# A change to a kernel

A Trainium2 kernel in raw Bass. Each change is traced through the code before it is run; then its result is given, and at the end why.

## The inputs

From the reference program:

~~~python
D_MODEL = 1024
BATCH = 1
SEQ = 1024
DEPTH = 2
DEC_BATCH = 1
DEC_SEQ = 32
PAST_LEN = 1024
CHUNK = 64
Q_BLOCK = 128
HEAD_DIM = 64
FOX_HEADS = 6
FOX_W = FOX_HEADS * HEAD_DIM
SWA_HEADS = 6
SWA_KV_HEADS = 2
SWA_GROUP = SWA_HEADS // SWA_KV_HEADS
SWA_W = SWA_HEADS * HEAD_DIM
SWA_KV_W = SWA_KV_HEADS * HEAD_DIM
WINDOW = 128
WINDOW_CHUNKS = WINDOW // CHUNK
MLA_HEADS = 4
MLA_Q_LORA = 256
MLA_KV_LORA = 128
MLA_NOPE = 64
MLA_ROPE = 32
MLA_V = 64
MLA_QK = MLA_NOPE + MLA_ROPE
MLA_W = MLA_HEADS * MLA_V
ROPE_BASE = 10000.0
MIX_W = FOX_W + SWA_W + MLA_W
D_FF = 2816
CONV_W = 3
EPS = 1e-6
NEG_INF = -1e30
IN_SIZES = (FOX_W, FOX_W, FOX_W, FOX_HEADS, SWA_W, SWA_KV_W, SWA_KV_W, MLA_Q_LORA, MLA_KV_LORA, MLA_ROPE)
IN_W = sum(IN_SIZES)
IN_CUTS = tuple(int(c) for c in np.cumsum(IN_SIZES)[:-1])
kernel_name = 'hybrid_fox_swa_mla_convffn_stream_step'
~~~

The reference program's inputs, by name, type and shape:

~~~text
x_prompt: float32 [1, 1024, 1024]
x_sample: float32 [1, 32, 1024]
cache_fox_k: float32 [2, 1, 1024, 6, 64]
cache_fox_v: float32 [2, 1, 1024, 6, 64]
cache_fox_logf: float32 [2, 1, 1024, 6]
cache_swa_k: float32 [2, 1, 128, 2, 64]
cache_swa_v: float32 [2, 1, 128, 2, 64]
cache_mla_ckv: float32 [2, 1, 1024, 128]
cache_mla_krope: float32 [2, 1, 1024, 32]
state_ffn_conv: float32 [2, 1, 2, 2816]
g_norm1: float32 [2, 1024]
w_in: float32 [2, 1024, 2214]
b_fox_f: float32 [2, 6]
g_fox_q: float32 [2, 64]
g_fox_k: float32 [2, 64]
g_swa_q: float32 [2, 64]
g_swa_k: float32 [2, 64]
swa_sinks: float32 [2, 6]
g_mla_cq: float32 [2, 256]
g_mla_ckv: float32 [2, 128]
w_mla_uq: float32 [2, 256, 384]
w_mla_ukv: float32 [2, 128, 512]
g_mla_q: float32 [2, 96]
g_mla_k: float32 [2, 96]
g_mix_out: float32 [2, 1024]
w_out: float32 [2, 1024, 1024]
g_norm2: float32 [2, 1024]
w_ffn_up: float32 [2, 1024, 5632]
w_ffn_conv: float32 [2, 3, 2816]
b_ffn_conv: float32 [2, 2816]
w_ffn_down: float32 [2, 2816, 1024]
~~~

## The kernel

This version passes the check below. Parts that the changes do not touch are left out, as marked.

~~~python
import itertools
import math
from contextlib import ExitStack, contextmanager
import numpy as np
import concourse.bass as bass
from concourse import mybir
F32 = mybir.dt.float32
F32R = mybir.dt.float32r
ACT = mybir.ActivationFunctionType
ALU = mybir.AluOpType
AX = mybir.AxisListType.X
P = 128
# ... lines 13 to 17 left out
TOK = SEQ + DEC
DC = D // P
QT = SEQ // P
# ... lines 21 to 23 left out
HD = 64
FOXH, SWAH, SWAKV, MLAH = 6, 6, 2, 4
# ... lines 26 to 47 left out
    def __init__(self, eng, sem, base=0):
        self.eng, self.sem, self.base, self.n = eng, sem, base, 0
# ... lines 50 to 59 left out
def bcast(ap, shape, *axes):
    for a in axes:
        ap = ap.unsqueeze(a)
    return ap.broadcast_to(shape)
C_ID, C_TRI, C_ONE, C_MFOX, C_MMLA, C_COS = 0, 128, 256, 384, 512, 640
# ... lines 65 to 71 left out
def const_table():
# ... lines 73 to 80 left out
    inv = (np.float32(10000.0) ** (-np.arange(half, dtype=np.float32) / np.float32(half))).astype(np.float32)
# ... lines 82 to 104 left out
class Places:
# ... lines 106 to 114 left out
    XT, Y = LO, LO
    END = LO + 33792
    ROW_OF_PROJ = 4 * IN_W
# ... lines 118 to 130 left out
class Rows:
    def __init__(self, k, lay):
        self.k, self.lay = k, lay
        sem = k.sems["vec"]
        self.rows_in, self.scaled = sem["r"], sem["d"]
# ... lines 136 to 138 left out
    def load(self, sp):
        k, lay = self.k, self.lay
        for at, src in self.free:
            sp.dma_start(k.row[:, at:at + src.shape[1]], src[lay].partition_broadcast(P)).then_inc(self.rows_in, 16)
    def scale(self, dve):
        row = self.k.row
# ... lines 145 to 147 left out
        last.then_inc(self.scaled, 1)
        dve.wait_ge(self.scaled, 1)
        mq = row[:, R_MQ:R_MQ + MQK]
        dve.tensor_tensor(mq, mq, row[:, R_MK:R_MK + MQK], ALU.mult).then_inc(self.scaled, 1)
class Load:
    def __init__(self, nc, k, places, bank):
        self.k, self.bank = k, bank
        sem = k.sems["tok"]
# ... lines 156 to 159 left out
        row = places.ROW_OF_PROJ
# ... lines 161 to 188 left out
    def turn_vectors(self, pe, l):
        ident = self.k.const[:, C_ID:C_ID + P]
# ... lines 191 to 195 left out
        pe.transpose(self.bank[:, 7, (2 * l + 1) * P:(2 * l + 1) * P + self.rest], self.vst[0:self.rest, 2 * l + 1, :],
                     ident[0:self.rest, 0:self.rest]).then_inc(self.vec_turned, 1)
    def turn(self, pe, t):
        n, ident = self.rows(t), self.k.const[:, C_ID:C_ID + P]
# ... lines 200 to 216 left out
    def scalar(self, act, t):
# ... lines 218 to 220 left out
        act.activation(self.hi[:, :, at], self.gx[:, :, at], ACT.Copy).then_inc(self.hi_done, 1)
# ... lines 222 to 243 left out
    def vector_root(self, dve, t):
        k = self.k
        dve.wait_ge(self.rooted, t + 1)
        dve.reciprocal(k.rs1[:, t:t + 1], k.rs1[:, t:t + 1]).then_inc(self.inverted, 1)
# ... lines 248 to 255 left out
    def scale_ready(self, act, t):
        act.wait_ge(self.inverted, t + 1)
        act.wait_ge(self.tile_moved[t], 32)
class MixedNorm:
    GROUPS, EARLY = 2, 6
# ... lines 261 to 269 left out
        sem = k.sems["mix"]
# ... lines 271 to 317 left out
    def scalar(self, act, n):
        if 0 <= n < self.PIECES:
            c, at = self.piece(n)
            act.wait_ge(self.normed, self.pieces0 + n + 1)
            act.activation(self.hi[:, c, at], self.y[:, c, at], ACT.Copy).then_inc(self.hi_done, 1)
    lowered = 0
    def pool_upto(self, pool, upto):
        for n in range(self.lowered, min(upto, self.PIECES)):
            c, at = self.piece(n)
            pool.wait_ge(self.hi_done, self.pieces0 + n + 1)
            if n:
                pool.wait_ge(self.lo_done, self.pieces0 + n)
            pool.tensor_tensor(self.lo[:, c, at], self.y[:, c, at], self.hi[:, c, at].bitcast(F32), ALU.subtract)\
                .then_inc(self.lo_done, 1)
            self.lowered = n + 1
            if n < QT:
                v, inverse = self.keys
                pool.wait_ge(self.lo_done, self.pieces0 + n + 1)
                pool.tensor_tensor(v[:, n], v[:, n], bcast(inverse[:, n, :], [P, MLAH, MQK], 2), ALU.mult)\
                    .then_inc(self.keys_done, 1)
                pool.wait_ge(self.keys_done, QT * self.lay + n + 1)
    def last_pieces(self):
        return [(n, t, self.EARLY + c) for n, (t, c) in enumerate(itertools.product(range(NT), range(2)))]
    def last_scalar(self, act, bank):
# ... lines 342 to 351 left out
        for n, t, c in self.last_pieces():
            act.wait_ge(self.normed, self.last0 + n + 1)
            act.activation(self.hi[:, c, self.cols(t)], self.y[:, c, self.cols(t)], ACT.Copy).then_inc(self.hi_done, 1)
# ... lines 355 to 390 left out
class ProjectIn:
# ... lines 392 to 394 left out
        self.k, self.lay, self.bank, self.proj, self.beside, self.rows = k, lay, bank, proj, beside, rows
        S = places.SLOT
# ... lines 397 to 400 left out
        sem = k.sems["win"]
# ... lines 402 to 405 left out
    def steps(self, eng, body, first=0):
# ... lines 407 to 432 left out
    def split(self, act, step):
        i, b = divmod(step, 2)
        act.wait_ge(self.raw_in[b], 16 * i + 16)
        act.activation(self.whi[b][:, :, :], self.raw[b][:, :, :], ACT.Copy).then_inc(self.hi_done[b], 1)
# ... lines 437 to 462 left out
        k, per, NB, bank = self.k, self.per, self.NB, self.bank
# ... lines 464 to 490 left out
        self.ld = load
# ... lines 492 to 508 left out
def first_layer_in(nc, k, places, proj, prep):
    with nc.psum_tensor("bank_a", [P, 8, 512], F32) as bank:
        prep.use(bank[:, 3:5, :])
        rows, ld = Rows(k, 0), Load(nc, k, places, bank)
        pin = ProjectIn(nc, k, 0, places, bank, proj, prep, rows)
        front = FrontOfFirst(ld)
        with nc.Block() as block:
            @block.sync
            def _(sp):
                sp.dma_start(k.const[:, :], k.consts).then_inc(ld.const_in, 16)
# ... lines 519 to 539 left out
            def _(dve):
# ... lines 541 to 546 left out
                dve.wait_ge(ld.lo_done, TT)
                pin.vector_samples(dve)
                rows.scale(dve)
                dve.wait_ge(ld.tile_moved[QT], 32)
# ... lines 551 to 557 left out
class FrontOfNext:
# ... lines 559 to 562 left out
    def __init__(self, k, bank, tail, ffn):
        self.k, self.bank, self.tail, self.ffn = k, bank, tail, ffn
        sem = k.sems["next"]
        self.summed, self.rooted, self.inverted = sem["sum"], sem["rt"], sem["iv"]
# ... lines 567 to 576 left out
    def scalar_tile(self, act, t):
# ... lines 578 to 585 left out
        act.wait_ge(self.inverted, 1)
    def vector(self, dve):
# ... lines 588 to 590 left out
        dve.reciprocal(k.rs1[0:DEC, QT:TT], k.rs1[0:DEC, QT:TT]).then_inc(self.inverted, 1)
class Prepare:
# ... lines 593 to 601 left out
    def __init__(self, nc, k, lay, places, proj):
        self.k, self.lay, self.proj = k, lay, proj
        small = [places.SMALL]
        def T(n, shape):
            at = small[0]
            small[0] = at + 4 * math.prod(shape[1:])
            assert small[0] <= places.LOW
            return places.at(f"{n}_{lay}", shape, at)
# ... lines 610 to 616 left out
        sem = k.sems["fox"]
        self.cached, self.stored, self.act_steps, self.dve_steps = (sem[n] for n in ("cl", "st", "act", "dve"))
# ... lines 619 to 623 left out
    def load_store(self, sp, columns_ready):
# ... lines 625 to 634 left out
        sp.wait_ge(self.dve_steps, self.LATENTS)
# ... lines 636 to 640 left out
        sp.wait_ge(self.dve_steps, self.LOGF)
        out(k.fox_logf_p[lay, 0].rearrange("(t p) h -> p t h", p=P), lf[:, 0:QT])
        out(k.fox_logf_s[lay, 0], lf[0:DEC, QT])
        sp.wait_ge(self.dve_steps, self.FOX_K)
# ... lines 645 to 648 left out
    def scalar_latents(self, act):
        own = Steps(act, self.act_steps)
        eps = self.k.const[:, C_EPS:C_EPS + 1]
        act.wait_ge(self.dve_steps, self.LAT_SUMS)
# ... lines 653 to 655 left out
    def scalar_fox(self, act):
        x, ax, e, u, r, lf = (self.g[:, n] for n in range(6))
        own = Steps(act, self.act_steps, 3)
        act.wait_ge(self.dve_steps, self.FOX_SUMS)
        own.after(act.activation(e, ax, ACT.Exp, scale=-1.0))
        act.wait_ge(self.dve_steps, self.ONE_PLUS)
# ... lines 662 to 665 left out
    def vector(self, dve, columns_ready):
# ... lines 667 to 693 left out
        for n, (v, w, row) in enumerate(((self.cq, QLORA, R_CQ), (self.ckv, KVLORA, R_CKV))):
# ... lines 695 to 726 left out
        for at, row in ((FOXH, R_FK), (0, R_FQ)):
            v = self.fox[:, :, at:at + FOXH]
            own.after(dve.tensor_tensor(v, v, bcast(self.ssf[:, :, at:at + FOXH], [P, TT, FOXH, HD], 3), ALU.mult))
            own.after(dve.tensor_tensor(v, v, bcast(k.row[:, row:row + HD], [P, TT, FOXH, HD], 1, 1), ALU.mult))
        assert own.n == self.FOX_Q
class SwaHeads:
    NH = SWAH + SWAKV
    SCALED = 3 * TT
    def __init__(self, nc, k, lay, s, proj):
        self.k, self.lay, self.proj = k, lay, proj
        self.sq = s.enter_context(nc.sbuf_tensor("ssq" + k.tag, [P, 2, self.NH, HD], F32))
        self.ss = s.enter_context(nc.sbuf_tensor("sss" + k.tag, [P, TT, self.NH], F32))
        self.heads = proj[:, :, O_SQ:O_SV].rearrange("p t (h d) -> p t h d", d=HD)
        sem = k.sems["swa"]
        self.pool_steps, self.summed, self.inverse_steps, self.stored = (sem[n] for n in ("p", "sum", "inv", "st"))
        self.squared = self.scaled = False
# ... lines 743 to 749 left out
    def pool_upto(self, pool, upto):
        own = Steps(pool, self.pool_steps)
        if upto >= 8 and not self.squared:
            self.squared = True
            for t in range(TT):
                if t >= 2:
                    pool.wait_ge(self.summed, t - 1)
                own.after(pool.tensor_tensor(self.sq[:, t % 2], self.heads[:, t], self.heads[:, t], ALU.mult))
        if upto >= 20 and not self.scaled:
            self.scaled = True
            own = Steps(pool, self.pool_steps, TT)
            pool.wait_ge(self.inverse_steps, 2)
            row = lambda at, n: bcast(self.k.row[:, at:at + HD], [P, n, HD], 1)
            for t in range(TT):
                v = self.heads[:, t]
                own.after(pool.tensor_tensor(v, v, bcast(self.ss[:, t], [P, self.NH, HD], 2), ALU.mult))
                own.after(pool.tensor_tensor(v[:, 0:SWAH], v[:, 0:SWAH], row(R_SQ, SWAH), ALU.mult))
                own.after(pool.tensor_tensor(v[:, SWAH:], v[:, SWAH:], row(R_SK, SWAKV), ALU.mult))
# ... lines 768 to 772 left out
    def scalar(self, act, n):
        if n == 9:
            own = Steps(act, self.inverse_steps)
            act.wait_ge(self.summed, TT)
            own.after(act.activation(self.ss[:, :, :], self.ss[:, :, :], ACT.Ln, scale=1.0 / HD,
                                     bias=self.k.const[:, C_EPS:C_EPS + 1]))
            own.after(act.activation(self.ss[:, :, :], self.ss[:, :, :], ACT.Exp, scale=-0.5))
def fox_rows(nc, k, prep, frow):
    with ExitStack() as s:
        ps = s.enter_context(nc.psum_tensor("fps" + k.tag, [P, 2, 512], F32))
        psF = s.enter_context(nc.psum_tensor("fpsF" + k.tag, [P, QT, P], F32))
        sem = k.sems["fox"]
# ... lines 785 to 787 left out
        with nc.Block() as block:
# ... lines 789 to 802 left out
            def _(act):
                act.wait_ge(f_turned, 1)
                act.activation(frow[0][:, :], psF[0:FOXH, :, :].rearrange("p t n -> p (t n)"), ACT.Copy,
# ... lines 806 to 815 left out
def attend_prompt(nc, k, kind, heads, kdim, q_of, k_of, v_of, kv_of, yT, yc, frow=None, alibi=None, beside=None, also=None,
                  gain=None):
    swa, fox, mla = (kind == n for n in ("swa", "fox", "mla"))
    pairs = heads // 2
    R = pairs * QT
    AHEAD, RQ = 3, 4
    def first(i):
        return max(i - 1, 0) if swa else 0
    units = []
    for r in range(R):
        i = r % QT
        if i + 1 - first(i) <= 4:
            units.append((r, (0, 1), True))
        else:
# ... lines 830 to 836 stand in the diff
        kT = [T("kT" + n, [96, 2, 2, SEQ], F32R) for n in ("hi", "lo")]
        NPR = 3
        pr = T("pr", [P, NPR, 2, 512])
# ... lines 840 to 845 stand in the diff
        psX = s.enter_context(nc.psum_tensor("psX" + kind + k.tag, [P, 2, 2, P], F32))
# ... lines 847 to 854 stand in the diff
            return (i + 1 - first(i)) * P
        shared = [(j, width(r)) for j, (r, es, _) in enumerate(units) if len(es) == 2]
        def shared_to(j):
            return sum(1 for n, _ in shared if n <= j)
        def next_tile(m):
            if 1 <= m <= NU and units[m - 1][2] and units[m - 1][0] + AHEAD < R:
                return units[m - 1][0] + AHEAD
        def units_to(r):
            return sum(1 for u in units if u[0] <= r)
        with nc.Block() as block:
            @block.sync
            def _(sp):
                if swa:
                    sp.dma_start(bias[:, :, :], alibi).then_inc(loaded, 16)
                if fox:
                    for p in range(pairs):
# ... lines 871 to 874 left out
                        for n in range(2):
                            if p == 0:
                                sp.wait_ge((cleared, dve_cleared)[n], 1)
# ... lines 878 to 882 left out
                    also(sp)
            @block.gpsimd
            def _(pool):
                if kdim < 96:
                    jobs = [(kT[0][64:96, 0], 0.0), (qT[0][64:96], 0.0)] + [(qT[0][64:65], 1.0)] * fox + \
                           [(kT[0][64:96, 1], 0.0), (kT[1][64:96, 1], 0.0)]
# ... lines 889 to 895 stand in the diff
                    pool.wait_ge(inverted, n + 1)
                    if n:
# ... lines 898 to 904 stand in the diff
            def _(pe):
                def turn_tile(r):
                    p, i = divmod(r, QT)
                    if r:
                        pe.wait_ge(x_lo, r)
                    for e in range(2):
                        h = 2 * p + e
                        pe.transpose(psX[0:kdim, 0, e, :], q_of(h)[:, i, :], ident)
                        last = pe.transpose(psX[0:kdim, 1, e, :], k_of(kv_of(h))[:, i, :], ident)
# ... lines 914 to 920 stand in the diff
                        pe.wait_ge(x_lo, r + 1)
                        if kdim < 96 and m == 0:
                            pe.wait_ge(cleared, 2 + fox)
                            pe.wait_ge(dve_cleared, 2)
                        if kdim < 96 and r == QT:
                            pe.wait_ge(cleared, 4 + fox)
                        if fox:
                            pe.wait_ge(row_in[p % 2], 64 * (p // 2 + 1))
                        if m >= 2:
                            pe.wait_ge(expd, m - 1)
                        f, w = first(i) * P, width(r)
                        for e in es:
                            both = len(es) == 2
                            for a in range(0, w, 512):
# ... lines 935 to 937 left out
                                for j, (x, y) in enumerate(((0, 0), (0, 1), (1, 0))):
# ... lines 939 to 942 left out
                                    last = pe.matmul(bank[:, n - P:n], k.identr[:, :],
                                                     (k.mfoxr if fox else k.mmlar)[:, :], start=False, stop=True)
                        last.then_inc(scored, 1)
                    if next_tile(m):
                        turn_tile(next_tile(m))
                    j = m - 2
# ... lines 949 to 955 stand in the diff
                        if j:
                            pe.wait_ge(t_low, j)
                            pe.wait_ge(t_high, j)
                        for n, e in enumerate(es):
                            flat = pr[:, j % NPR, n, :] if len(es) == 2 else \
                                pr[:, j % NPR].rearrange("p e n -> p (e n)")
                            for b in range(nb):
                                last = pe.transpose(psT[:, 4 * n + b, :], flat[:, b * P:(b + 1) * P], ident)
                        last.then_inc(turned, 1)
                    j = m - 3
                    if 0 <= j < NU and units[j][2]:
                        r = units[j][0]
# ... lines 968 to 977 stand in the diff
                                                 start=(b == 0), stop=(b == nb - 1))
                        last.then_inc(mixed, 1)
            @block.scalar
            def _(act):
                def high_part(r):
                    p, i = divmod(r, QT)
                    act.wait_ge(x_done, r + 1)
                    act.activation(qT[0][0:kdim, r % RQ, :, :], psX[0:kdim, 0], ACT.Copy, scale=gain if mla else 1.0)
                    act.activation(kT[0][0:kdim, p % 2, :, i * P:(i + 1) * P], psX[0:kdim, 1], ACT.Copy)\
# ... lines 987 to 993 stand in the diff
                    if 0 <= j < NU:
                        r, es, _ = units[j]
                        nb = min(4, width(r) // P)
                        act.wait_ge(turned, j + 1)
                        if r >= 2:
                            act.wait_ge(mixed, r - 1)
                        act.activation(pT[:, r % 2, es[0], 0:nb, :], psT[:, 0:nb, :], ACT.Copy).then_inc(t_low, 1)
                    if m < NU:
                        r, es, _ = units[m]
                        w = width(r) + sink
# ... lines 1004 to 1006 left out
                        for n, e in enumerate(es):
                            src, dst = psS[:, m % 2], pr[:, m % NPR]
                            if len(es) == 2:
                                src, dst = src[:, n, :], dst[:, n, :]
                            else:
                                src, dst = (v.rearrange("p e n -> p (e n)") for v in (src, dst))
# ... lines 1013 to 1024 stand in the diff
            def _(dve):
                own = Steps(dve, dve_steps)
                def low_part(r):
                    p, i = divmod(r, QT)
                    dve.wait_ge(x_hi, r + 1)
                    hi = qT[0][0:kdim, r % RQ, :, :].bitcast(F32)
                    if mla:
# ... lines 1032 to 1036 left out
                    dve.tensor_tensor(kT[1][0:kdim, p % 2, :, at], psX[0:kdim, 1],
                                      kT[0][0:kdim, p % 2, :, at].bitcast(F32), ALU.subtract).then_inc(x_lo, 1)
                if kdim < 96:
                    dve.memset(kT[1][64:96, 0].bitcast(F32), 0.0).then_inc(dve_cleared, 1)
                    dve.memset(qT[1][64:96].bitcast(F32), 0.0).then_inc(dve_cleared, 1)
                for r in range(AHEAD):
# ... lines 1043 to 1049 stand in the diff
                        ne = len(es)
                        dve.wait_ge(scored, m + 1)
                        if swa:
                            v = psS[:, m % 2, :, 0:w]
                            dve.tensor_tensor(v, v, bias[:, h:h + 2, 2 * P - w:2 * P], ALU.add)
                            own.after(dve.tensor_copy(psS[:, m % 2, :, w], k.row[:, R_SINK + h:R_SINK + h + 2]))
                        v = psS[:, m % 2, :, 0:w + sink] if ne == 2 else \
                            psS[:, m % 2].rearrange("p e n -> p (e n)")[:, 0:w]
                        dve.tensor_reduce(nmax[:, m, 0:ne], v, AX, ALU.max, negate=True).then_inc(maxed, 1)
                    j = m - 1
                    if 0 <= j < NU:
# ... lines 1061 to 1068 stand in the diff
                            v = pr[:, j % NPR].rearrange("p e n -> p (e n)")[:, 0:w]
                            dve.tensor_scalar(v, v, rtot[:, j, 0:1], None, ALU.mult).then_inc(normed, 1)
                    j = m - 2
                    if 0 <= j < NU:
                        r, es, _ = units[j]
                        nb = width(r) // P
                        dve.wait_ge(turned, j + 1)
                        if r >= 2:
                            dve.wait_ge(mixed, r - 1)
                        if len(es) == 2:
                            dve.tensor_copy(pT[:, r % 2, 1, 0:nb, :], psT[:, 4:4 + nb, :]).then_inc(t_high, 1)
                        else:
# ... lines 1081 to 1086 stand in the diff
    RB = 928
    def __init__(self, k, lay, proj):
        self.k, self.lay = k, lay
        past = lambda a, w: proj[:, 0:QT, a:a + w]
        self.kc, self.vc = past(0, FOXH * HD), past(FOXH * HD, FOXH * HD)
        self.ckc, self.krc = past(768, KVLORA), past(896, ROPE)
        sem = k.sems["cache"]
# ... lines 1094 to 1103 left out
class SampleHeads:
    PAIRS, GROUPS = 3, 2
    ROWS = [P, P // 2]
# ... lines 1107 to 1110 left out
    OLD = WIN - CHUNK
    zeros = 7
    def __init__(self, nc, k, lay, places, proj, yT, fs, caches, sem, stack, psS, psT, psO, psQ,
                 queries_out):
        self.k, self.lay, self.proj, self.yT, self.fs, self.caches = k, lay, proj, yT, fs, caches
        self.psS, self.psT, self.psO, self.psQ, self.queries_out = psS, psT, psO, psQ, queries_out
        (self.zeroed, self.q_turned, self.q_done, self.turned, self.act_out, self.dve_out, self.swa_in, self.y_done,
         self.dve_steps) = (sem[n] for n in ("z", "qt", "qd", "t", "ta", "td", "in", "y", "d"))
        self.scored, self.maxed, self.expd, self.normed, self.mixed = (sem[n] for n in ("s", "m", "e", "n", "o"))
        tag = k.tag
        T = lambda n, shape: stack.enter_context(nc.sbuf_tensor(n + tag, shape, F32))
        hole = lambda n, shape, t, col: places.in_proj(n + tag, shape, t, col)
        self.kT = T("fkT", [P, self.PAIRS, PAST + DEC])
        self.pr = [T("fpr", [P, PAST + DEC]), self.kT[:, 0, :]]
        self.rb, self.rb_new = proj[0:64, 0:QT, caches.RB:caches.RB + P], hole("frb", [64, DEC], 4, 1760)
        self.lb, self.fq = hole("flb", [64, 2 * P], 1, 1440), hole("ffq", [64, DEC], 2, 1760)
        self.pT, self.pT_new = proj[:, 0:QT, 0:2 * P], hole("fpT", [P, 2 * P], 3, 1440)
# ... lines 1128 to 1130 left out
        self.spT = [hole("spT", [P, P], 7, 1632), T("spTn", [P, P]), T("spT1", [P, 64]), T("spTn1", [P, 64])]
        self.st, self.sink = hole("sst", [P, 4, 2, 2], 5, 1760), hole("ssink", [P, 2], 5, 1776)
    def row_of(self, swa, h):
        return HD * (h // (SWAH // SWAKV)) if swa else HD * (h % 2)
# ... lines 1135 to 1140 left out
    def zero(self, pool):
        jobs = ((self.qz[0][:, :, :], 0.0), (self.qz[1][:, :, :], 0.0), (self.rb[0:32], 0.0), (self.rb[32:64], 1.0),
                (self.rb_new[0:32, :], 0.0), (self.rb_new[32:64, :], 1.0), (self.fq[32:64, :], 0.0))
        for n, (v, value) in enumerate(jobs):
# ... lines 1145 to 1147 left out
    def turn_queries(self, pe):
        proj, ident = self.proj, self.k.const[:, C_ID:C_ID + P]
        for n in range(2 * self.PAIRS):
            at = (O_FQ, O_SQ)[n // self.PAIRS] + P * (n % self.PAIRS)
            pe.transpose(self.psO[:, n * DEC:(n + 1) * DEC], proj[0:DEC, QT, at:at + P], ident[0:DEC, 0:DEC])
        pe.transpose(self.psO[0:MQK, 256:256 + P], self.k.row[:, R_MQ:R_MQ + MQK], ident).then_inc(self.q_turned, 1)
    def place_queries(self, dve):
        dve.wait_ge(self.q_turned, 1)
        dve.wait_ge(self.zeroed, self.zeros)
        dve.tensor_copy(self.k.mgain[0:MQK, 0:1], self.psO[0:MQK, 256:257])
        for swa in range(2):
            for h in range(FOXH):
                e, r, n = 64 * (h % 2), self.row_of(swa, h), self.PAIRS * swa + h // 2
                dve.tensor_copy(self.qz[swa][r:r + HD, h // 2, DEC * (h % 2):DEC * (h % 2 + 1)],
                                self.psO[e:e + HD, n * DEC:(n + 1) * DEC])
        for h in range(SWAH):
            e = DEC * (h % 4)
            last = dve.tensor_copy(self.sink[e:e + DEC, h // 4:h // 4 + 1],
                                   self.k.row[e:e + DEC, R_SINK + h:R_SINK + h + 1])
        last.then_inc(self.q_done, 1)
    def place_gates(self, dve):
# ... lines 1169 to 1171 left out
        dve.tensor_tensor(self.lb[32:64, :].rearrange("p (a n) -> p a n", n=DEC),
                          const[32:64, C_SEL:C_SEL + n].rearrange("p (a n) -> p a n", n=DEC),
                          bcast(self.fq[32:64, :], [32, self.GROUPS * 4, DEC], 1), ALU.mult).then_inc(self.q_done, 1)
# ... lines 1175 to 1182 left out
    def bank_free(self, pe, n):
        if n == self.PROBS:
            pe.wait_ge(self.queries_out, TT)
        elif n > self.PROBS:
# ... lines 1187 to 1221 left out
    def turn_swa_keys(self, pe):
        ident, old = self.k.const[:, C_ID:C_ID + P], self.OLD
# ... lines 1224 to 1226 left out
        pe.transpose(self.psT[:, 1, 0:DEC], self.proj[0:DEC, QT, O_SK:O_SV], ident[0:DEC, 0:DEC]).then_inc(self.turned, 1)
    def take_swa_keys(self, act):
        act.wait_ge(self.turned, self.SWA_KEYS + 1)
        act.activation(self.skT[:, 0:self.OLD], self.psT[:, 0, 0:self.OLD], ACT.Copy)
        act.activation(self.skT[:, self.OLD:SKEYS], self.psT[:, 1, 0:DEC], ACT.Copy).then_inc(self.act_out, 1)
    def score_fox(self, pe, g):
        R, psS = self.ROWS[g], self.psS
# ... lines 1234 to 1236 left out
        if g:
            pe.wait_ge(self.expd[0], g)
# ... lines 1239 to 1248 left out
    def score_swa(self, pe, g):
        pe.wait_ge(self.q_done, 1)
        self.taken(pe, self.PROBS, 0)
        if g:
            pe.wait_ge(self.expd[1], g)
# ... lines 1254 to 1258 left out
    def scores(self, swa, g):
        R = self.ROWS[g]
        return self.psO[0:R, 0:SKEYS] if swa else self.psS[0:R].rearrange("p a n -> p (a n)")[:, 0:PAST + DEC]
    def probs(self, swa, g):
        R = self.ROWS[g]
# ... lines 1264 to 1266 left out
    def maxima(self, dve, own, swa, g):
        R, k, v, mx = self.ROWS[g], self.k, self.scores(swa, g), self.stat(0, swa, g)
# ... lines 1269 to 1278 left out
    def exponents(self, act, swa, g):
        mx = self.stat(0, swa, g)
        act.wait_ge(self.maxed[swa], g + 1)
        last = act.activation(self.probs(swa, g), self.scores(swa, g), ACT.Exp, bias=mx,
                              accum_out=self.stat(1, swa, g))
        if swa:
            last = act.activation(self.stat(3, swa, g), mx, ACT.Exp, bias=self.sink[0:self.ROWS[g], g:g + 1])
        last.then_inc(self.expd[swa], 1)
    def normalise(self, dve, own, swa, g):
        tot, rtot, pr = self.stat(1, swa, g), self.stat(2, swa, g), self.probs(swa, g)
        dve.wait_ge(self.expd[swa], g + 1)
# ... lines 1290 to 1292 left out
        dve.tensor_scalar(pr, pr, rtot, None, ALU.mult).then_inc(self.normed[swa], 1)
    def prob_job(self, n):
        return divmod(n - self.PROBS, 4)
    def turn_probs(self, pe, n):
        g, part = self.prob_job(n)
        R = self.ROWS[g]
        ident = self.k.const[0:R, C_ID:C_ID + R]
# ... lines 1300 to 1313 left out
    def take_probs(self, eng, copy, n):
        g, part = self.prob_job(n)
        R, psT = self.ROWS[g], self.bank(n)
# ... lines 1317 to 1326 left out
    def mix_fox(self, pe, p):
        g, e = p // 2, 64 * (p % 2)
        pe.wait_ge(self.caches.v_in, 16)
        pe.wait_ge(self.expd[0], self.GROUPS)
# ... lines 1331 to 1348 left out
    def place_pair(self, dve, swa, p):
        dve.wait_ge(self.mixed[swa], 1 if swa else p + 1)
        src = self.psO[:, 64 * p:64 * p + 64] if swa else self.psS[:, p, 0:64]
        for h in (2 * p, 2 * p + 1):
            e, r, c = 64 * (h % 2), self.row_of(swa, h), DEC * (h % 2)
            dve.tensor_copy(self.yT[e:e + HD, 3 * swa + p, SEQ:TOK], src[r:r + HD, c:c + DEC]).then_inc(self.y_done, 1)
    def group_done(self, eng, g):
        eng.wait_ge(self.y_done, 2 * FOXH - 2 if g else 2 * FOXH)
def latents_and_samples(nc, k, lay, places, proj, qm, km, vm, mixed, yT, fs, caches):
# ... lines 1358 to 1361 left out
    with own_semaphores(nc, "smp", "z qt qd t ta td in y d", [("s", 2), ("m", 2), ("e", 2), ("n", 2), ("o", 2)]) as sem, \
            ExitStack() as s:
        T = lambda n, shape: s.enter_context(nc.sbuf_tensor("m" + n + k.tag, shape, F32))
# ... lines 1365 to 1372 left out
        bank = lambda n: s.enter_context(nc.psum_tensor(n + k.tag, [P, 512], F32))
        psX, psQ, psK, psO = bank("mpsX"), bank("mpsQ"), bank("mpsK"), bank("mpsO")
        psS = s.enter_context(nc.psum_tensor("mpsS" + k.tag, [P, 3, 512], F32))
        psT = s.enter_context(nc.psum_tensor("mpsT" + k.tag, [P, 4, P], F32))
        (w_in, d, turned, x_out, q_done, k_done, q_out, k_out, k_squared, k_summed, q_summed, zeroed, inverse_steps) = (
            k.sems["mla"][n] for n in ("w", "dve", "t", "xo", "q", "k", "qo", "ko", "ksq", "ksum", "qsum", "z", "inv"))
        smp = SampleHeads(nc, k, lay, places, proj, yT, fs, caches, sem, s, psS, psT, psO, psQ, q_out)
        PROBS, PROMPT = smp.PROBS, mixed.GROUPS * NT
        prompt_banks, sample_banks = (psT[:, :, :].rearrange("p t n -> p (t n)"), psQ), (psX, psK)
        ident = k.const[:, C_ID:C_ID + P]
# ... lines 1383 to 1390 left out
        with nc.Block() as block:
# ... lines 1392 to 1477 left out
            def _(act):
                eps = k.const[:, C_EPS:C_EPS + 1]
                inverse = Steps(act, inverse_steps)
                copy = lambda dst, src, scale: act.activation(dst, src, ACT.Copy, scale=scale)
                def copy_turned(m):
# ... lines 1483 to 1487 left out
                    act.activation(cT[m % 2][:, c0:3, 0:n],
                                   psX[:, 0:3 * P].rearrange("p (c n) -> p c n", n=P)[:, c0:3, 0:n],
                                   ACT.Copy).then_inc(x_out, 1)
                copy_turned(0)
                for m in range(KT):
# ... lines 1493 to 1501 left out
                    act.activation(vm[0:n, j, :, :], kv[:, :, NOPE:], ACT.Copy).then_inc(k_out, 1)
# ... lines 1503 to 1625 left out
def attend_latent_sample(nc, k, q_new, tiles, yT, yc, weights):
# ... lines 1627 to 1631 left out
    with own_semaphores(nc, "lat", "qt qd x s d m e n t o y", [("xo", 2), ("to", 2)]) as sem, ExitStack() as s:
        T = lambda n, shape: s.enter_context(nc.sbuf_tensor("l" + n + k.tag, shape, F32))
        kT, qz, pr, pT = T("kT", [P, MLAH, keys]), T("qz", [P, MLAH, DEC]), T("pr", [P, keys]), T("pT", [P, TT, P])
        st = T("st", [P, 3])
        mx, tot, rtot = (st[:, n:n + 1] for n in range(3))
        psS = s.enter_context(nc.psum_tensor("lpsS" + k.tag, [P, NPC, 512], F32))
        psX = s.enter_context(nc.psum_tensor("lpsX" + k.tag, [P, 2, 4, P], F32))
        psQ = s.enter_context(nc.psum_tensor("lpsQ" + k.tag, [P, 4, P], F32))
        psO = s.enter_context(nc.psum_tensor("lpsO" + k.tag, [P, 2, 512], F32))
        (q_turned, q_done, x_done, scored, dve_steps, maxed, expd, normed, t_done, mixed, y_done, x_out, t_out) = (
            sem[n] for n in ("qt", "qd", "x", "s", "d", "m", "e", "n", "t", "o", "y", "xo", "to"))
        ident = k.const[:, C_ID:C_ID + P]
# ... lines 1644 to 1650 left out
        def unload_probs(eng, copy, b):
            for j in range(b, PJ, 2):
# ... lines 1653 to 1655 left out
                copy(pT[0:r, a:z, :], psX[0:r, b, 0:z - a, :]).then_inc(t_out[b], 1)
        with nc.Block() as block:
# ... lines 1658 to 1701 left out
            def _(act):
# ... lines 1703 to 1707 left out
                act.activation(pr[:, :].rearrange("p (a n) -> p a n", a=NPC), psS[:, :, 0:pw], ACT.Exp, bias=mx,
                               accum_out=tot).then_inc(expd, 1)
                unload_probs(act, copy, 0)
            @block.vector
            def _(dve):
# ... lines 1713 to 1721 left out
                dve.wait_ge(expd, 1)
                own.after(dve.reciprocal(rtot, tot))
                dve.tensor_scalar(pr[:, :], pr[:, :], rtot, None, ALU.mult).then_inc(normed, 1)
                unload_probs(dve, copy, 1)
                for p in range(pairs):
                    dve.wait_ge(mixed, p + 1)
                    for h in (2 * p, 2 * p + 1):
                        e, c = 64 * (h % 2), DEC * (h % 2)
                        dve.tensor_copy(yT[e:e + HD, yc + p, SEQ:TOK], psO[e:e + HD, p, c:c + DEC]).then_inc(y_done, 1)
def w_out_block(k, lay, step):
    return k.w_out[lay].rearrange("(c p) n -> p c n", p=P)[:, :, bass.ds(step * P, P)]
class ProjectOut:
    O = DC * NT
    def __init__(self, nc, k, lay, places):
        self.k, self.lay = k, lay
        S, tag = places.SLOT, f"_{lay}"
# ... lines 1738 to 1744 left out
        sem = k.sems["wout"]
        (self.raw_in, self.hi_w, self.lo_w, self.x_in, self.tile_done, self.added, self.x_hi, self.x_lo, self.squared,
         self.squares_added, self.summed, self.logged, self.rooted, self.x_out, self.x_all) = (
             sem[n] for n in ("raw", "hi", "lo", "x", "done", "add", "xh", "xl", "sq", "acc", "sum", "ln", "rs", "xo", "xa"))
# ... lines 1749 to 1771 left out
    def high(self, act, m):
# ... lines 1773 to 1776 left out
        act.activation(self.whi[:, self.slot(m)], self.raw[:, b], ACT.Copy).then_inc(self.hi_w[b], 1)
# ... lines 1778 to 1843 left out
    def tensor(self, pe, mixed):
        bank, y_hi, y_lo = self.bank, mixed.hi, mixed.lo
# ... lines 1846 to 1852 left out
        early, late = range(mixed.EARLY), range(mixed.EARLY, DC)
# ... lines 1854 to 1859 left out
        for m in range(2):
            for t in range(NT):
                mixed.last_split(pe, t)
                third(m, t, late).then_inc(self.tile_done[m], 1)
# ... lines 1864 to 1877 left out
class ConvFFN:
# ... lines 1879 to 1885 left out
    def __init__(self, nc, k, lay, places, bank, pout):
        self.k, self.lay, self.bank, self.pout = k, lay, bank, pout
# ... lines 1888 to 1896 left out
        self.tl = places.at("ftl" + tag, [2 * self.EXT * FC, P], places.TL)
        sem = k.sems["ffn"]
        (self.cleared, self.raw_in, self.hi_done, self.split, self.a_done, self.a_out, self.row_done, self.conv_steps,
         self.conv_done, self.gelu_done, self.b_done, self.b_out, self.u_hi, self.u_lo, self.p_done, self.p_out,
         self.t_done, self.t_out, self.stored, self.state_in, self.scaled) = (sem[n] for n in (
# ... lines 1902 to 1938 left out
    def store_state(self, sp):
        n = self.EXT * FC
        sp.wait_ge(self.t_out, 1)
        row = lambda d: d[self.lay, 0].rearrange("t (c p) -> (t c) p", p=P)
        sp.dma_start(row(self.k.ffn_conv_p), self.tl[0:n, :]).then_inc(self.stored, 16)
        sp.dma_start(row(self.k.ffn_conv_s), self.tl[n:2 * n, :]).then_inc(self.stored, 16)
# ... lines 1945 to 1952 left out
    def scale(self, pool, g, e):
# ... lines 1954 to 1958 left out
        pool.tensor_tensor(w, w, self.rsb[:, SEQ:TOK], ALU.mult).then_inc(self.scaled, 1)
    def pool(self, pool):
        A0, B0, D0, D1, A1, B1 = range(6)
        def body(g, n0, last=False):
# ... lines 1963 to 1982 left out
        k, whi, wlo, bank, pout = self.k, self.whi, self.wlo, self.bank, self.pout
# ... lines 1984 to 2040 left out
    def high_first(self, act, b):
        act.wait_ge(self.raw_in[b], 16)
        act.activation(self.whi[:, (self.A0, self.B0)[b]], self.raw[:, b], ACT.Copy).then_inc(self.hi_done, 1)
    def scalar(self, act):
# ... lines 2045 to 2047 left out
        def high_weights(g, roles, o):
            peeled = isinstance(g, int)
            for r in roles:
# ... lines 2051 to 2061 left out
                act.activation(self.whi[:, r], self.raw[:, o % 2], ACT.Copy).then_inc(self.hi_done, 1)
                o += 1
        def rows_of(g, e):
# ... lines 2065 to 2067 left out
            act.activation(ax[:, e, SB:SB + EXT], self.vst[:, :, bass.ds(ch, 1)].rearrange("p t c -> p (t c)"),
                           ACT.Copy).then_inc(self.state_in, 1)
# ... lines 2070 to 2072 left out
            act.activation(tl_v(EXT), ax[:, e, RW - EXT:RW], ACT.Copy).then_inc(self.row_done, 1)
            act.wait_ge(self.conv_done, 2 * g + (e + 1))
            act.activation(cb[:, e, :], cb[:, e, :], ACT.Gelu_apprx_tanh).then_inc(self.gelu_done, 1)
        def high_of(g, e):
# ... lines 2077 to 2080 left out
            act.activation(uhi[:, e, SEQ:TOK], cb[:, e, SB:CL], ACT.Copy).then_inc(self.u_hi, 1)
        def body(g, last=False):
# ... lines 2083 to 2099 left out
        act.activation(self.tl[:, :], self.bank[0:2 * EXT * FC, 5, 0:P], ACT.Copy).then_inc(self.t_out, 1)
    def vector(self, dve, behind):
        EXT, SB, CL, RW, REST, ax, cb, bank, rsb = (self.EXT, self.SB, self.CL, self.RW, self.REST, self.ax, self.cb,
                                                    self.bank, self.rsb)
# ... lines 2104 to 2135 left out
        def gate_of(g, e):
            dve.wait_ge(self.scaled, 2 * g + (e + 1))
# ... lines 2138 to 2181 left out
class Tail:
# ... lines 2183 to 2187 left out
        sem = k.sems["next"]
# ... lines 2189 to 2199 left out
    def scalar(self, act):
        for o in range(self.O):
# ... lines 2202 to 2204 left out
            act.activation(self.k.hi[:, m, at], x, ACT.Copy, scale=self.gain[:, m:m + 1]).then_inc(self.hi_done, 1)
# ... lines 2206 to 2232 left out
class StoreTokens:
    NB = 3
    def __init__(self, nc, k, lay, places, bank, ffn):
        self.k, self.bank, self.ffn = k, bank, ffn
        self.xout = [places.at(f"xout{b}", [P, D], places.WHI + o) for b, o in enumerate((0, 4096, 16384))]
        sem = k.sems["out"]
# ... lines 2239 to 2244 left out
    def turn(self, pe, t):
        n, ident = self.rows(t), self.k.const[:, C_ID:C_ID + P]
# ... lines 2247 to 2259 left out
    def scalar(self, act):
        for t in range(TT):
# ... lines 2262 to 2264 left out
            act.activation(self.xout[t % self.NB][0:self.rows(t), :], self.tile(t), ACT.Copy).then_inc(self.copied, 1)
# ... lines 2266 to 2274 left out
def layer_out(nc, k, lay, places, mixed, pout, proj, prep):
    last = lay == DEPTH - 1
    with nc.psum_tensor(f"bank_b{lay}", [P, 8, 512], F32) as bank:
        pout.bank = bank
# ... lines 2279 to 2357 left out
def own_semaphores(nc, name, singles, several=()):
    with ExitStack() as s:
        one = lambda n: s.enter_context(nc.semaphore(f"{name}_{n}"))
        sem = {n: one(n) for n in singles.split()}
        for n, m in several:
            sem[n] = [one(f"{n}{i}") for i in range(m)]
        yield sem
        restart(nc, [x for v in sem.values() for x in (v if isinstance(v, list) else [v])])
def program(nc, k):
# ... lines 2367 to 2390 left out
    with ExitStack() as s:
        T = lambda n, shape, dt=F32: s.enter_context(nc.sbuf_tensor(n, shape, dt))
        k.const = T("const", [P, C_N])
        k.identr, k.mfoxr, k.mmlar = (T(n, [P, P], F32R) for n in ("identr", "mfoxr", "mmlar"))
        k.vec, k.row, k.rs1 = [T(f"vec{l}", [P, V_N]) for l in range(DEPTH)], T("row", [P, R_N]), T("rs1", [P, TT + 1])
# ... lines 2396 to 2402 left out
        with own_semaphores(nc, "tok", "const vt vr t st g hi lo ss rt iv clr", [("x", TT), ("feat", DEPTH)]) as sem:
# ... lines 2404 to 2409 left out
def mixers(nc, k, lay, places, proj, prep, used):
    left, right = ExitStack(), ExitStack()
    def rt(n, shape, dt=F32, where=right):
        return where.enter_context(nc.sbuf_tensor(n + k.tag, shape, dt, side="right"))
    def keep(stack, n, size):
        stack.enter_context(nc.sbuf_tensor(n + k.tag, [P, size // 4], F32))
    keep(left, "proj_kept", places.SMALL)
    rt("y_kept", [P, (nc.sbuf_top - places.base - places.Y) // 4])
    yT = places.at("yT" + k.tag, [P, DC, TOK], places.Y)
    mixed, pout = MixedNorm(k, lay, places, yT), ProjectOut(nc, k, lay, places)
    cols = lambda o: (lambda h: proj[:, :, o + HD * h:o + HD * (h + 1)])
    caches = SampleCaches(k, lay, proj)
    with ExitStack() as f:
# ... lines 2423 to 2425 left out
        attend_prompt(nc, k, "fox", FOXH, HD, cols(O_FQ), cols(O_FK),
                      lambda h, t: proj[:, t, O_FV + HD * h:O_FV + HD * (h + 1)], lambda h: h, yT, 0, frow=frow,
                      beside=swa, also=swa.store)
# ... lines 2429 to 2435 left out
        mixed.roots = rt("yrs", [P, mixed.GROUPS, TOK], where=f)
        mixed.key_roots = rt("ykr", [P, QT, MLAH], where=f)
        mixed.keys = (km[:, QT:2 * QT], mixed.key_roots)
# ... lines 2439 to 2483 left out
~~~

## The check

Each version is built for the chip and then run in the instruction-level simulator with its race detector on. The run must end, and the outputs must be finite and agree with the reference within bounds. A version can fail by a data race, a semaphore race, a deadlock, NaN or inf, wrong values, a read of memory that it has not written, or a refusal by the build. The simulator fills memory that was never written with NaN and refuses most reads of bytes that still belong to an earlier tile.

## Change 1, to the kernel above

~~~diff
--- before.py
+++ after.py
@@ -830,7 +830,7 @@
             units += [(r, (0,), False), (r, (1,), True)]
     NU = len(units)
     sink = 1 if swa else 0
-    with own_semaphores(nc, "att", "clr ld x xh xl s m e n t tl th o y d iv pn dc", [("row", 2)]) as sem, \
+    with own_semaphores(nc, "att", "clr ld x xh xl s m e n t tl th o y d iv pn dc sc ty", [("row", 2)]) as sem, \
             ExitStack() as s:
         T = lambda n, shape, dt=F32: s.enter_context(nc.sbuf_tensor(n + kind + k.tag, shape, dt))
         qT = [T("qT" + n, [96, RQ, 2, P], F32R) for n in ("hi", "lo")]
@@ -840,6 +840,9 @@
         pT = T("pT", [P, 2, 2, 2 if swa else QT, P])
         st = T("st", [P, 3, NU, 2])
         nmax, tot, rtot = (st[:, n] for n in range(3))
+        late = not mla
+        if late:
+            inv, yrow = T("inv", [P, R, 2]), T("yrow", [P, 2, 2, HD])
         if swa:
             bias = T("bias", [P, SWAH, 2 * P])
         psS = s.enter_context(nc.psum_tensor("psS" + kind + k.tag, [P, 2, 2, 512], F32))
@@ -847,8 +850,8 @@
         psT = s.enter_context(nc.psum_tensor("psT" + kind + k.tag, [P, 8, P], F32))
         psO = s.enter_context(nc.psum_tensor("psO" + kind + k.tag, [P, 512], F32))
         (cleared, loaded, row_in, x_done, x_hi, x_lo, scored, maxed, expd, normed, turned, t_low, t_high, mixed,
-         y_done, dve_steps, inverted, pool_normed, dve_cleared) = (sem[n] for n in ("clr", "ld", "row", "x", "xh", "xl", "s", "m", "e", "n", "t", "tl",
-                                                "th", "o", "y", "d", "iv", "pn", "dc"))
+         y_done, dve_steps, inverted, pool_normed, dve_cleared, scaled, y_turned) = (sem[n] for n in ("clr", "ld", "row", "x", "xh", "xl", "s", "m", "e", "n", "t", "tl",
+                                                "th", "o", "y", "d", "iv", "pn", "dc", "sc", "ty"))
         ident = k.const[:, C_ID:C_ID + P]
         def width(r):
             i = r % QT
@@ -889,7 +892,9 @@
                     for n, (rows, value) in enumerate(jobs):
                         pool.memset(rows.bitcast(F32), value).then_inc(cleared, 1)
                         pool.wait_ge(cleared, n + 1)
-                for n, (j, w) in enumerate(shared):
+                if late and beside:
+                    beside.pool_upto(pool, NU)
+                for n, (j, w) in enumerate([] if late else shared):
                     if beside and j > n:
                         pool.wait_ge(pool_normed, n)
                         beside.pool_upto(pool, j - 4)
@@ -898,7 +903,7 @@
                         pool.wait_ge(pool_normed, n)
                     v = pr[:, j % NPR, :, 0:w]
                     pool.tensor_tensor(v, v, bcast(rtot[:, j, :], [P, 2, w], 2), ALU.mult).then_inc(pool_normed, 1)
-                if beside:
+                if beside and not late:
                     pool.wait_ge(pool_normed, len(shared))
                     beside.pool_upto(pool, NU)
             @block.tensor
@@ -914,7 +919,13 @@
                     last.then_inc(x_done, 1)
                 for r in range(AHEAD):
                     turn_tile(r)
-                for m in range(NU + 3):
+                for m in range(NU + 3 + late):
+                    j = m - 4
+                    if late and 0 <= j < NU and units[j][2]:
+                        r = units[j][0]
+                        pe.wait_ge(scaled, r + 1)
+                        pe.transpose(psO[:, P:2 * P], yrow[:, r % 2].rearrange("p e d -> p (e d)"), ident)\
+                          .then_inc(y_turned, 1)
                     if m < NU:
                         r, es, ends = units[m]
                         p, i = divmod(r, QT)
@@ -949,7 +960,9 @@
                     if 0 <= j < NU:
                         r, es, _ = units[j]
                         nb = width(r) // P
-                        if len(es) == 2:
+                        if late:
+                            pe.wait_ge(expd, j + 1)
+                        elif len(es) == 2:
                             pe.wait_ge(pool_normed, shared_to(j))
                         else:
                             pe.wait_ge(normed, j + 1 - shared_to(j))
@@ -968,10 +981,14 @@
                         p, i = divmod(r, QT)
                         pe.wait_ge(t_low, j + 1)
                         pe.wait_ge(t_high, j + 1)
+                        nb = width(r) // P
                         if r:
                             pe.wait_ge(y_done, r)
-                        nb = width(r) // P
-                        for b in range(nb):
+                        for e in range(2 if late else 0):
+                            for b in range(nb):
+                                last = pe.matmul(psO[:, 64 * e:64 * e + HD], pT[:, r % 2, e, b, :],
+                                                 v_of(kv_of(2 * p + e), first(i) + b), start=(b == 0), stop=(b == nb - 1))
+                        for b in range(0 if late else nb):
                             for e in range(2):
                                 last = pe.matmul(psO[64 * e:64 * e + HD, 0:P],
                                                  v_of(kv_of(2 * p + e), first(i) + b), pT[:, r % 2, e, b, :],
@@ -987,7 +1004,16 @@
                        .then_inc(x_hi, 1)
                 for r in range(AHEAD):
                     high_part(r)
-                for m in range(NU + 3):
+                def take_y(j):
+                    if 0 <= j < NU and units[j][2]:
+                        r = units[j][0]
+                        p, i = divmod(r, QT)
+                        act.wait_ge(y_turned if late else mixed, r + 1)
+                        act.activation(yT[:, yc + p, i * P:(i + 1) * P], psO[:, P:2 * P] if late else psO[:, 0:P],
+                                       ACT.Copy).then_inc(y_done, 1)
+                for m in range(NU + 3 + late):
+                    if late:
+                        take_y(m - 4)
                     if next_tile(m):
                         high_part(next_tile(m))
                     j = m - 2
@@ -1013,12 +1039,8 @@
                             last = act.activation(dst[:, 0:w], src[:, 0:w], ACT.Exp, bias=nmax[:, m, n:n + 1],
                                                   accum_out=tot[:, m, n:n + 1])
                         last.then_inc(expd, 1)
-                    j = m - 3
-                    if 0 <= j < NU and units[j][2]:
-                        r = units[j][0]
-                        p, i = divmod(r, QT)
-                        act.wait_ge(mixed, r + 1)
-                        act.activation(yT[:, yc + p, i * P:(i + 1) * P], psO[:, 0:P], ACT.Copy).then_inc(y_done, 1)
+                    if not late:
+                        take_y(m - 3)
                     if beside:
                         beside.scalar(act, m - 3)
             @block.vector
@@ -1043,7 +1065,7 @@
                     low_part(r)
                 if swa:
                     dve.wait_ge(loaded, 16)
-                for m in range(NU + 2):
+                for m in range(NU + 2 + 2 * late):
                     if m < NU:
                         r, es, _ = units[m]
                         w, h = width(r), 2 * (r // QT)
@@ -1061,8 +1083,11 @@
                         r, es, _ = units[j]
                         w = width(r)
                         dve.wait_ge(expd, j + 1)
-                        inverse = dve.reciprocal(rtot[:, j, 0:len(es)], tot[:, j, 0:len(es)])
-                        if len(es) == 2:
+                        inverse = dve.reciprocal(inv[:, r, es[0]:es[-1] + 1] if late else rtot[:, j, 0:len(es)],
+                                                 tot[:, j, 0:len(es)])
+                        if late:
+                            inverse.then_inc(inverted, 1)
+                        elif len(es) == 2:
                             inverse.then_inc(inverted, 1)
                         else:
                             own.after(inverse)
@@ -1081,6 +1106,15 @@
                             dve.tensor_copy(pT[:, r % 2, es[0], 4:nb, :], psT[:, 4:nb, :]).then_inc(t_high, 1)
                     if next_tile(m):
                         low_part(next_tile(m))
+                    j = m - 3
+                    if late and 0 <= j < NU and units[j][2]:
+                        r = units[j][0]
+                        dve.wait_ge(inverted, j + 1)
+                        dve.wait_ge(mixed, r + 1)
+                        if r >= 2:
+                            dve.wait_ge(y_turned, r - 1)
+                        dve.tensor_tensor(yrow[:, r % 2], psO[:, 0:P].rearrange("p (e d) -> p e d", e=2),
+                                          bcast(inv[:, r, :], [P, 2, HD], 2), ALU.mult).then_inc(scaled, 1)
                     if beside:
                         beside.vector(dve, m - 2)
 class SampleCaches:
~~~

### Trace

1. Hunks in order.
- Semaphores: "att" gains `sc` and `ty`.
- Tiles: `late = not mla`; `inv` [P, R, 2] and `yrow` [P, 2, 2, HD] for fox and swa.
- Unpacking: `scaled, y_turned`.
- Pool: when late, `beside.pool_upto(pool, NU)` follows the memsets and the loop over `shared` is empty.
- PE: one more trip; a transpose of `yrow` into `psO[:, P:2 * P]`; transposing `pr` waits on `expd`; the mix puts queries on partitions, `psO[:, 64*e:64*e+HD]`.
- ACT: `take_y` moves to the top of the trip at m-4 and reads `psO[:, P:2*P]`.
- DVE: two more trips; the reciprocal goes to `inv`; a product `psO * inv` goes to `yrow`.

2. Unit counts. Fox: 3 pairs, QT=8, R=24; i=0..3 give one shared unit, i=4..7 two each, so NU=36. Swa: at most 2 blocks per row, so NU=24, all shared. MLA has `late` False: ranges are NU+3, NU+3 and NU+2, `take_y(m - 3)` stays at its old place, and the conditional expressions never touch `inv`. MLA is unchanged.

3. Does the new product have the right orientation? `pT[:, r % 2, e, b, :]` is [keys, queries] and is the stationary operand; V is [keys, 64] and moves. The Trainium skill's TensorE page gives `lhsT.T @ rhs`, hence [queries, 64]. Head e lands in columns 64e..64e+63. Transposing `yrow` viewed as "p (e d)" gives partition 64e+d and column query, the layout of the old output at `psO[64*e:64*e+HD, 0:P]`. The yT destination is the same.

4. Is `inv` indexed properly? Shared unit: es=(0,1), `inv[:, r, 0:2]` from `tot[:, j, 0:2]`. Fox i=4 has units (4,(0,),False) and (4,(1,),True): j=4 writes `inv[:,4,0:1]`, j=5 writes `inv[:,4,1:2]`, each from `tot[:, j, 0:1]`, where the exponent puts it since n enumerates from 0. Each unit increments `inverted` once, so `dve.wait_ge(inverted, j + 1)` at the ending unit j=5 needs 6 and covers both halves. That wait also closes the same-engine read after write. `bcast(inv[:, r, :], [P, 2, HD], 2)` makes [P,2,1] into [P,2,64], matching `psO[:, 0:P]` as [P,2,64]. One input is PSUM and one SBUF, which VectorE permits.

5. Two accumulation groups share the psO bank. The loop finishes all b for e=0 before e=1 starts with `start=(b == 0)`. The PSUM page says a first matmul clears bits over the bank, not data, so e=0's finished sums survive. The later `yrow` transpose also clears bits, but the next mix begins with start=True. No group is open across either.

6. Can two engines meet in bank psO? For row r: the mix increments `mixed`; DVE waits `mixed, r + 1`, reads, and increments `scaled`; PE waits `scaled, r + 1`, transposes, and increments `y_turned`; ACT waits `y_turned, r + 1`, reads, and increments `y_done`; the mix of r+1 waits `pe.wait_ge(y_done, r)` with r+1 in place of r. The chain is strictly serial, so neither a collision nor an overwrite fits in it.

7. yrow slots. Row 2 reuses slot 0; DVE waits `y_turned, r - 1` = 1, meaning transpose 0 has completed. Row 23 waits for 22, so transposes 0..21 are done, including 21 in its own slot. Closed.

8. Is `pr` reuse still safe with the normalising waits gone? PE transposes unit j after `expd, j + 1`, and no engine rewrites `pr` when late. ACT at trip m writes slot m%3, whose last reader was the transpose of unit m-3. Earlier in the same trip ACT waits `turned, j + 1` with j=m-2, i.e. m-1, which exceeds the needed m-2. At m=3: waits for 2, needs 1. At m=NU-1=35: waits for 34, needs 33. Closed by that wait.
psS reuse holds through `expd, m - 1`. psT reuse still waits `t_low, j` and `t_high, j`; pT reuse waits `mixed, r - 1`.

9. Does the added PE wait close a cycle? Trip m=10 in fox: j=6, which is (5,(0,),False), so nothing runs. Trip m=9: j=5, r=4. PE waits scaled=5 before scoring unit 9. DVE supplies it at the end of its trip 8 (j=5). That trip needs `scored` 9 (PE trip 8), `expd` 8 (ACT trip 7), `turned` 7 (PE trip 8, unit 6), `x_hi` of any next tile (ACT trip 8, after PE trip 8's transposes), and `mixed` 5 (PE trip 8, j=5).
PE trip 8's mix needs `t_low` 6 (ACT trip 7), `t_high` 6 (DVE trip 7), and y_done 4, from unit 3, taken by ACT at the top of trip 7. ACT trip 8 needs turned 7 and maxed 9, both from trip 8. Nothing reaches PE trip 9, so no cycle appears.

10. All consecutive shared units, the tighter case (swa, m=10): PE transposes r=6, then mixes r=7 later in the trip, waiting y_done 7. ACT's first act in trip 10 is `take_y(6)`, needing y_turned 7, already issued by PE in that trip. Had `take_y` stayed after the `turned` and exponent work, the order would be looser; at the top it precedes every ACT wait of the trip.
First trips: m<4 gives negative j and skips. Last: DVE j=NU-1 falls at m=NU+2; PE and ACT finish it at m=NU+3, inside range(NU+4). `next_tile` is bounded by NU.

11. Pool work moved ahead. In fox `beside` is SwaHeads. Memsets come first, so PE's `cleared` waits do not depend on it. Squares wait on `summed`, raised by DVE; scaling waits `inverse_steps, 2`, raised by ACT at n==9 (m=12) after summed reaches 9. Pool has no `pr` work left that anything awaits, so holding it at the scaling wait blocks no attention trip. Its writes occur earlier relative to attention, but concern `heads` columns O_SQ..O_SV while fox reads O_FQ, O_FK, O_FV; `sq` and `ss` are guarded by the same counts. SwaHeads.vector is left out; it gets n up to NU+1=37. SwaHeads.scalar gets n up to 36 and acts only at 9. Whether vector ignores the two additional values cannot be seen, though it already received n=-2 and -1 and so must select its trips.

12. Space: 192+1024 = 1216 B per partition. Fox visibly takes qT 8192, kT 32768, pr 12288, pT 16384, st 864, but the kept places and constants are partly left out, so the total cannot be formed. Two semaphores are added; the total is likewise hidden.

13. Weighing. The arithmetic, bank order, buffer reuse and waits all close. The riskiest new access is the DVE read of `psO[:, 0:P]` in the bank PE also uses for the transpose; `pe.wait_ge(scaled, r + 1)` together with `pe.wait_ge(y_done, r)` closes it. The remaining doubt is space and the unseen `vector` of SwaHeads. The forecast is a pass.

Verdict before the run: it passes the check (chance of passing: 83 in 100).

### Result

The version passed the check. It also gave the right result on a Trainium2 chip.

## Why change 1 passed

A near version failed with a data race:

~~~text
PsumBankConflict: PSUM bank conflict (core 0): DVE READ(psOfox_0) and the earlier PE WRITE(psOfox_0) both use PSUM bank 7, partitions 0-31, and nothing orders them: the earlier instruction is PE instruction #2190 and engine DVE is only synchronized with PE instructions through #2189.
Prior Instruction I-2445 :  PE Matmult wait:S[att_sc]>=1 out=[dt.float32@psOfox_0_set+128:[[512, 128], [1, 128]]] in=[dt.float32@const_set:[[1409, 128], [1, 128]], dt.float32@yrowfox_0_set:[[256, 128], [1, 128]]] start_tensor_calc=True stop_tensor_calc=True is_transpose=True tile_size=(128, 128) tile_position=(0, 0)  update:S[att_ty]++1
[cut]
~~~

From that version to this one (the hunks that bear on the fault; 2 others are left out):

~~~diff
--- before.py
+++ after.py
@@ -921,4 +921,10 @@
                     turn_tile(r)
                 for m in range(NU + 3 + late):
+                    j = m - 4
+                    if late and 0 <= j < NU and units[j][2]:
+                        r = units[j][0]
+                        pe.wait_ge(scaled, r + 1)
+                        pe.transpose(psO[:, P:2 * P], yrow[:, r % 2].rearrange("p e d -> p (e d)"), ident)\
+                          .then_inc(y_turned, 1)
                     if m < NU:
                         r, es, ends = units[m]
@@ -977,7 +983,5 @@
                         pe.wait_ge(t_high, j + 1)
                         nb = width(r) // P
-                        if late and r:
-                            pe.wait_ge(scaled, r)
-                        elif r:
+                        if r:
                             pe.wait_ge(y_done, r)
                         for e in range(2 if late else 0):
@@ -991,12 +995,4 @@
                                                  start=(b == 0), stop=(b == nb - 1))
                         last.then_inc(mixed, 1)
-                    j = m - 4
-                    if late and 0 <= j < NU and units[j][2]:
-                        r = units[j][0]
-                        pe.wait_ge(scaled, r + 1)
-                        if r:
-                            pe.wait_ge(y_done, r)
-                        pe.transpose(psO[:, P:2 * P], yrow[:, r % 2].rearrange("p e d -> p (e d)"), ident)\
-                          .then_inc(y_turned, 1)
             @block.scalar
             def _(act):
~~~

The dangerous spot is bank psO. The transpose of row r writes `psO[:, P:2 * P]`, while DVE reads `psO[:, 0:P]` for its product.

In the near version, where rows r and r+1 end in neighbouring units, as rows 0 and 1 do, PE issued the mix of row r+1 after `pe.wait_ge(scaled, r)` (with r+1 in place of r), and only then the transpose of row r. DVE's `dve.wait_ge(mixed, r + 1)`, taken for row r+1, was met by that mix and said nothing of the transpose behind it. The message fits: #2190 is the transpose with `wait:S[att_sc]>=1`, row 0, and DVE is synchronized only through #2189. The DVE read is likely row 1's product; its instruction is not printed.

Here the transpose stands at the head of the trip, ahead of the mix, and the mix waits `pe.wait_ge(y_done, r)`. Row r+1's mix therefore follows ACT's read of row r's transpose, which itself waits `y_turned`, so `mixed` now covers that transpose.

The deciding rule, from the message and the Trainium skill's PSUM page: different columns of one bank still conflict between engines, so order is owed per bank and quadrant. The page says such an overlap raises an error on the chip; the near version there is not run.

The trace in hindsight. Step 6 decided it: its chain `mixed`, `scaled`, `y_turned`, `y_done`, then the next mix, is exactly what the near version lacked. Recounted: 36 and 24 units; `scaled` 5 at PE trip 9; `turned` 34 against 33 needed at trip 35; 192+1024 = 1216 bytes.

Step 11 rested on left-out lines for `SwaHeads.vector`, which now receives n = 36 and 37, and for the DVE increments of `summed`; it did not treat the swa call, whose `beside` is not printed. Step 12 left the space total and semaphore count open. The pass settles these for the simulator, and the correct chip run settles that the build fits and gives the right result there.

To carry over. When a change makes PE write a second column range of a PSUM bank that another engine reads, check that the semaphore releasing each read comes from a PE instruction issued after that write, or that another wait chain covers it.
